# A change to a kernel

A Trainium2 kernel in raw Bass. Each change is traced through the code before it is run; then its result is given, and at the end why.

## The inputs

From the reference program:

~~~python
D_MODEL = 1024
BATCH = 1
SEQ = 512
DEPTH = 1
CHUNK = 64
HEAD_DIM = 64
SB_HEADS = 8
FOX_HEADS = 8
SB_WIDTH = SB_HEADS * HEAD_DIM
FOX_WIDTH = FOX_HEADS * HEAD_DIM
MIX_WIDTH = SB_WIDTH + FOX_WIDTH
FFN_HIDDEN = 2816
Q_BLOCK = 128
N_SUBLAYERS = 3
EPS = 1e-6
IN_COLS = 3 * SB_WIDTH + 4 * FOX_WIDTH + FOX_HEADS
kernel_name = 'hybrid_stickbreak_forgetting_macaron_block'
_drawn_inputs = setup_inputs
def setup_inputs(seed: int = 0) -> dict:
    key = jax.random.key(seed)
    ks = jax.random.split(key, 24)
    f32 = jnp.float32
    def nrm(k, shape, s):
        return jax.random.normal(k, shape, f32) * s
    def gain(k, shape):
        return 1.0 + 0.05 * jax.random.normal(k, shape, f32)
    d = D_MODEL
    return {
        'x': jax.random.normal(ks[0], (BATCH, SEQ, d), f32),
        'c': jax.random.normal(ks[1], (BATCH, d), f32),
        'w_ada': nrm(ks[2], (DEPTH, d, 3 * N_SUBLAYERS * d), 0.5 * d ** -0.5),
        'b_ada': nrm(ks[3], (DEPTH, 3 * N_SUBLAYERS * d), 0.02),
        'g_ffn1': gain(ks[4], (DEPTH, d)),
        'w_ffn1_up': nrm(ks[5], (DEPTH, d, 2 * FFN_HIDDEN), d ** -0.5),
        'w_ffn1_down': nrm(ks[6], (DEPTH, FFN_HIDDEN, d), FFN_HIDDEN ** -0.5),
        'g_mix': gain(ks[7], (DEPTH, d)),
        'w_in': nrm(ks[8], (DEPTH, d, IN_COLS), d ** -0.5),
        'b_forget': 2.0 + 0.5 * jax.random.normal(ks[9], (DEPTH, FOX_HEADS), f32),
        'g_fox_q': gain(ks[10], (DEPTH, HEAD_DIM)),
        'g_fox_k': gain(ks[11], (DEPTH, HEAD_DIM)),
        'g_sb_out': gain(ks[12], (DEPTH, SB_WIDTH)),
        'g_fox_out': gain(ks[13], (DEPTH, FOX_WIDTH)),
        'w_out': nrm(ks[14], (DEPTH, MIX_WIDTH, d), MIX_WIDTH ** -0.5),
        'g_ffn2': gain(ks[15], (DEPTH, d)),
        'w_ffn2_up': nrm(ks[16], (DEPTH, d, 2 * FFN_HIDDEN), d ** -0.5),
        'w_ffn2_down': nrm(ks[17], (DEPTH, FFN_HIDDEN, d), FFN_HIDDEN ** -0.5),
        'g_final': gain(ks[18], (d,)),
    }
def setup_inputs(seed=0):
    import zlib
    import numpy as np
    out = dict(_drawn_inputs(seed))
    spreads = {}
    factors = {'g_ffn1': 7.599,
     'g_mix': 3.992,
     'g_fox_q': 8.0,
     'g_fox_k': 8.0,
     'g_sb_out': 27.889,
     'g_fox_out': 42.478,
     'g_ffn2': 7.903}
    for name, (base, spread) in spreads.items():
        noise = np.random.default_rng([zlib.crc32(name.encode()), seed]).standard_normal(out[name].shape)
        drawn = base * np.exp(spread * noise) if base else spread * noise
        out[name] = __import__('jax').numpy.asarray(drawn.astype(out[name].dtype))
    for name, factor in factors.items():
        out[name] = (out[name] * factor).astype(out[name].dtype)
    return out
~~~

## The kernel

This version passes the check below. Parts that the changes do not touch are left out, as marked.

~~~python
from contextlib import ExitStack
import concourse.bass as bass
from concourse import mybir
ALU = mybir.AluOpType
ACT = mybir.ActivationFunctionType
F32 = mybir.dt.float32
F32R = mybir.dt.float32r
BF16 = mybir.dt.bfloat16
AX_X = mybir.AxisListType.X
EXP_LN_SET = "natural_log_exp_and_others"
P = 128
SEQ = 512
TB = SEQ // P
D = 1024
KC = D // P
FFN = 2816
FC = FFN // P
HD = 64
JOBS = 8
# ... lines 20 to 23 left out
WS = 1024
# ... lines 25 to 33 left out
T_MIX = T_DOWN1 + 3 * KC
N_MIX = 4 * 2 + 2 * JOBS + (JOBS - SBJ)
T_OUT = T_MIX + N_MIX
T_UP2 = T_OUT + KC
# ... lines 38 to 40 left out
SPLIT = 2
# ... lines 42 to 50 left out
def chunks():
# ... lines 52 to 56 left out
    for kind, n in order:
        out.append((kind, n, {"v": 0, "q": 0, "k": 1, "g": n % 2}[kind], tile))
        tile += 2 if kind == "v" else 1
    assert tile == T_MIX + N_MIX
    return out
CHUNKS = chunks()
PACE = 14
BEHIND = 3
# ... lines 65 to 71 stand in the diff
        spent[0] += array.get(step[0], 0)
    def banks_of(c):
        return (0, 1) if CHUNKS[c][0] == "v" else (CHUNKS[c][2],)
    def move(force=False):
        if not chains or (chains[0][0][0] == "stat" and not force and spent[0] - since["chain"] < LAG):
            return
        stage = chains[0].pop(0)
        emit(*stage)
        since["chain"] = spent[0]
        if stage[0] == "scale" and norms[stage[1]][2] is not None:
            for b in banks_of(norms[stage[1]][2]):
                since[b] = spent[0]
        if not chains[0]:
            chains.pop(0)
    def tick(force=False):
        if evacs:
            for b in banks_of(evacs[0][1]):
                since[b] = spent[0]
            emit(*evacs.pop(0))
        move(force)
    def head_norm(kind, n, chunk=None):
        m = len(norms)
        norms.append((kind, n, chunk))
# ... lines 95 to 108 stand in the diff
        if part == half == 0:
            if not force and (any(set(banks_of(c)) & set(banks_of(x)) for x in unread())
                              or any(spent[0] - since.get(b, -LAG) < LAG for b in banks_of(c))):
                return False
            while any(set(banks_of(c)) & set(banks_of(x)) for x in unread()):
                tick(True)
        queue.pop(0)
        emit("proj", tile + part, c, half)
        if half == 1:
            splits.append(("split", tile + part + SPLIT))
            if kind != "v" or part == 1:
                if kind in "qk" and n >= SBJ:
                    head_norm(kind, n, c)
                else:
                    evacs.append(("evac", c))
        return True
    def made_first(j):
        return ([("evac", c) for c, chunk in enumerate(CHUNKS) if chunk[0] in "qk" and chunk[1] == j < SBJ]
                + [("part", m) for m, norm in enumerate(norms) if norm[0] in "qk" and norm[1] == j])
    def split():
        for step in splits:
# ... lines 130 to 135 stand in the diff
        tick(True)
    tick(True)
    units = [(j, u) for j in range(JOBS) for u in range(5)]
    for p, (j, u) in enumerate(units):
        before = units[p - 1] if p else None
        due = min(total, at_start + PACE * (p + 1) // 10)
        while u == 0 and any(step in made_first(j) for step in evacs + [chain[-1] for chain in chains]):
            tick(True)
        emit("scores", j, u)
        emit("prep", j, u)
        move()
        if total - len(queue) < due:
            proj(total - len(queue) < due - BEHIND)
        decays = u == 4 and SBJ <= j + 1 < JOBS
        if decays:
            emit("decay", j + 1, 0)
        if u == 1 and j:
            emit("values", j - 1, 1)
            head_norm("o", j - 1)
        elif u == 4:
            emit("values", j, 0)
        move()
        if before:
            emit("turn", *before)
        emit("sum", j, u)
        split()
        if before:
            emit("unload", *before)
        emit("exp", j, u)
        tick()
        while total - len(queue) < due and proj(False):
            split()
            tick()
        if decays:
            emit("decay", j + 1, 1)
    emit("turn", *units[-1])
    emit("unload", *units[-1])
    emit("values", JOBS - 1, 1)
# ... lines 174 to 179 stand in the diff
def hybrid_block_kernel(
    nc: bass.Bass, x, c, w_ada, b_ada, g_ffn1, w_ffn1_up, w_ffn1_down, g_mix, w_in, b_forget,
    g_fox_q, g_fox_k, g_sb_out, g_fox_out, w_out, g_ffn2, w_ffn2_up, w_ffn2_down, g_final, out,
):
    ctx = ExitStack()
    with ctx:
        def sem(name):
# ... lines 187 to 203 left out
        w_hi = keep("w_hi", [P, SPLIT, WS], F32R)
        w_lo = keep("w_lo", [P, SPLIT, WS], F32R)
# ... lines 206 to 211 left out
        rowsel_f = keep("rowsel_f", [HD, JOBS])
        rowsel = keep("rowsel", [HD, JOBS], F32R)
# ... lines 214 to 218 left out
        gq8 = keep("gq8", [P, 1])
        b_f = keep("b_f", [JOBS, 1])
# ... lines 221 to 253 left out
        o_hi = keep("o_hi", [P, JOBS, SEQ], F32R)
        o_lo = keep("o_lo", [P, JOBS, SEQ], F32R)
        beyond = top[0]
        f_keys = keep("f_keys", [P, 2, SEQ])
        f_cum = keep("f_cum", [HD, SEQ], F32R)
# ... lines 259 to 263 left out
        wf_raw = at("wf_raw", [P, KC, JOBS], F32, beyond + 5 * SEQ * 4)
        assert top[0] <= 207 * 1024 and region + 2 * FC * SEQ * 4 + 2 * D * 4 + P * 8 <= 207 * 1024, top
        bank = [ctx.enter_context(nc.psum_tensor(f"bank{i}", [P, SEQ], F32)) for i in range(8)]
# ... lines 267 to 272 left out
        vec_zero, vec_in, fbias_in, wf_in = sem("vec_zero"), sem("vec_in"), sem("fbias_in"), sem("wf_in")
# ... lines 274 to 278 left out
        w_hi_done, w_lo_done, w_used = sem("w_hi_done"), sem("w_lo_done"), sem("w_used")
# ... lines 280 to 288 left out
        mix_zero = sem("mix_zero")
        wf_split, wf_split_hi, f_logit, f_act, f_dve = (
            sem("wf_split"), sem("wf_split_hi"), sem("f_logit"), sem("f_act"), sem("f_dve"))
# ... lines 292 to 301 left out
        nsq_done, stat_done, stat_read, nrstd_done, nrm_f32, nrm_gated, nrm_hi, nrm_lo = (
            sem("nsq_done"), sem("stat_done"), sem("stat_read"), sem("nrstd_done"), sem("nrm_f32"),
            sem("nrm_gated"), sem("nrm_hi"), sem("nrm_lo"))
# ... lines 305 to 316 left out
        def col(row, n=1):
            return vcol[:, row:row + n]
        R_BADA, R_G = 0, (NADA, NADA + KC, NADA + 2 * KC)
        R_GO = NADA + 3 * KC
        R_C = R_GO + JOBS
        R_GQ, R_GK = R_C + KC, R_C + KC + 1
        def tile8(buf, slot, k=KC):
            return buf[:, slot, 0:WS].rearrange("p (k n) -> p k n", k=KC)[:, 0:k, :]
# ... lines 325 to 336 left out
        def stage(p):
# ... lines 338 to 343 left out
        def norm_of(what, j):
            return [n for n, e in enumerate(NORMS) if e[0:2] == (what, j)][0]
        def chunk_read(ci):
            what, n, _, _ = CHUNKS[ci]
            if what == "v":
                return v_ready, 2 * n + 2
            if what == "g":
                return g_copy, n - SBJ + 1
            if n < SBJ:
                return qk_ready, 2 * n + 1 + int(what == "k")
            return nrm_f32, norm_of(what, n) + 1
# ... lines 355 to 369 left out
        def _(pool):
# ... lines 371 to 393 left out
            for p in range(ADA0):
                if ADA_ROLE[p] == "G":
                    pool.wait_ge(ada_first_in[p], 16)
                    by_cond(g, stage(p)).then_inc(ada_prod_pool, 1)
# ... lines 398 to 405 left out
            pool.wait_ge(w_used, T_MIX)
            for n, part in enumerate((v_hi[:, :, :, 1, :], v_lo[:, :, :, 1, :], pt_hi[:, :, ZERO_BLOCK, :],
                                      pt_lo[:, :, ZERO_BLOCK, :], f_cum[:])):
                g.memset(part.bitcast(F32), 0.0).then_inc(mix_zero, 1)
                pool.wait_ge(mix_zero, n + 1)
        @block.sync
        def _(sp):
# ... lines 413 to 423 left out
            def load_ada_first(p):
# ... lines 425 to 427 left out
                sp.dma_start(stage(p), ada_v[:, :, a * P:(a + 1) * P]).then_inc(ada_first_in[p], 16)
# ... lines 429 to 450 left out
            sp.dma_start(b_f[:], b_forget.rearrange("o h -> h o")).then_inc(fbias_in, 16)
            sp.dma_start(wf_raw[:], in_v[:, :, 7 * 512:7 * 512 + JOBS]).then_inc(wf_in, 16)
# ... lines 453 to 482 left out
            with sp.Fori(0, 2) as i:
                for n, (k0, nk) in enumerate(NAT_PARTS):
                    load_w(len(NAT_PARTS) * i + T_DOWN2 + n, n % RAW, tile2(w_raw, n % RAW)[:, 0:nk, :],
                           down_v[1][:, k0:k0 + nk, bass.ds(i * 512, 512)])
                    if n == RAW - 1:
                        sp.wait_ge(w_used, T_DOWN2)
# ... lines 489 to 495 left out
        def _(pe):
            mm = nc.tensor.matmul
            def three(dst, wh, wl, xh, xl, start, stop, skip=False):
                mm(dst, wh, xh, start=start, stop=False, skip_group_check=skip)
                mm(dst, wh, xl, start=False, stop=False, skip_group_check=skip)
                return mm(dst, wl, xh, start=False, stop=stop, skip_group_check=skip)
            def split_ready(t):
                pe.wait_ge(w_lo_done, t + 1)
# ... lines 504 to 510 left out
            def ada_column_first(p):
# ... lines 512 to 514 left out
                if ADA_ROLE[p] == "P":
                    pe.wait_ge(ada_first_in[p], 16)
                    for k in range(KC):
                        last = mm(b, stage(p)[:, k, :], cond[:, k:k + 1], start=k == 0, stop=k == KC - 1)
# ... lines 519 to 549 left out
            for k in range(KC):
# ... lines 551 to 554 left out
                for n in range(4):
                    hi, lo = (w_hi, w_lo) if n < SPLIT else (w2_hi, w2_lo)
                    if k == 0:
                        split_ready(n)
                    last = three(bank[2 * (n % 2) + n // 2][:], tile8(hi, n % 2)[:, k, :], tile8(lo, n % 2)[:, k, :],
                                 h_hi[:, k, :], h_lo[:, k, :], k == 0, k == KC - 1)
                    if k == KC - 1:
                        last.then_inc(w_used, 1)
            def up_pair(base, f, j, hid0, with_ada, first=False):
                for half in range(2):
                    split_ready(base + 2 * f + half)
                    if half == 0 and not first:
                        pe.wait_ge(hid_f32, hid0 + f - 1)
                    for k in range(KC):
                        last = three(bank[2 * half + j][:], tile8(w_hi, half)[:, k, :], tile8(w_lo, half)[:, k, :],
                                     h_hi[:, k, :], h_lo[:, k, :], k == 0, k == KC - 1)
                    last.then_inc(w_used, 1)
# ... lines 572 to 574 left out
            with pe.Fori(1, FC // 2) as i:
# ... lines 576 to 578 left out
            with pe.Fori(0, 2) as i:
                for j in range(4):
                    n = 4 * i + j
                    pe.wait_ge(x_upd, n + KC - 1)
                    for part, (k0, nk) in enumerate(DOWN_PARTS):
                        t = T_DOWN1 + 3 * j + part
                        split_ready(12 * i + t)
                        if part == 2:
                            pe.wait_ge(hid_done, FC)
                        for k in range(nk):
                            last = three(bank[j % 2][:], tile8(w_hi, t % 2)[:, k, :], tile8(w_lo, t % 2)[:, k, :],
                                         hid_hi[:, k0 + k, :], hid_lo[:, k0 + k, :],
                                         part == 0 and k == 0, k0 + k == FC - 1)
                        last.then_inc(w_used, 1)
                        if part:
                            a = 2 * j + part - 1
                            ada_column(8 * i + ADA_DOWN + a, a % 2)
            sum_squares(1)
            pe.wait_ge(wf_split, 1)
            pe.wait_ge(ada_out, NADA)
            for k in range(KC):
                pe.wait_ge(h_done, KC + k + 1)
# ... lines 601 to 607 stand in the diff
                kind = step[0]
                if kind == "proj":
                    _, t, ci, half = step
                    what, n, b, first_tile = CHUNKS[ci]
                    if half == 0:
                        split_ready(t)
                        if t == first_tile:
                            used = [last_on_bank[x] for x in ((0, 1) if what == "v" else (b,)) if x in last_on_bank]
                            for prior in sorted(set(used)):
                                pe.wait_ge(*chunk_read(prior))
                            for x in ((0, 1) if what == "v" else (b,)):
                                last_on_bank[x] = ci
                    if what == "v":
                        part = t - first_tile
                        for kk in range(2 * half, 2 * half + 2):
                            k = 4 * part + kk
                            for tb in range(TB):
                                dst = bank[tb // 2][:, (tb % 2) * 256:(tb % 2) * 256 + 256]
                                last = three(dst, h_hi[:, k, tb * P:(tb + 1) * P], h_lo[:, k, tb * P:(tb + 1) * P],
                                             tile4(w_hi, t % 2)[:, kk, :], tile4(w_lo, t % 2)[:, kk, :],
                                             k == 0 and tb % 2 == 0, k == KC - 1, skip=True)
                    else:
                        for k in range(4 * half, 4 * half + 4):
# ... lines 631 to 636 stand in the diff
                    unit = 5 * j + u
                    if u == 0:
                        if j < SBJ:
                            pe.wait_ge(qk_ready, 2 * j + 2)
                        else:
                            pe.wait_ge(nrm_lo, norm_of("k", j) + 1)
                    if unit >= 2:
                        pe.wait_ge(*z_read(unit - 2))
                    zb = bank[2 + unit % 2]
                    for h, i, c0 in UNITS[u]:
# ... lines 647 to 650 left out
                        three(zb[:, c0:c0 + n], q_h, q_l, k_h, k_l, True, False)
# ... lines 652 to 656 left out
                    last.then_inc(s_done, 1)
                elif kind == "turn":
                    _, j, u = step
                    unit = 5 * j + u
                    if j < SBJ:
                        pe.wait_ge(p_ready_sb, unit + 1)
                    else:
# ... lines 664 to 669 stand in the diff
                    last.then_inc(t_done, 1)
                elif kind == "values":
                    _, j, h = step
                    pe.wait_ge(pt_ready, 5 * j + (3 if h == 0 else 5))
                    pe.wait_ge(v_ready, 2 * (j // 2 + 1))
                    if j == 0 and h == 0:
                        pe.wait_ge(mix_zero, 5)
                    if h == 0 and j:
                        pe.wait_ge(nrm_f32, norm_of("o", j - 1) + 1)
                    slot, pl = (j // 2) % 2, j % 2
                    for kb in range(TB):
# ... lines 681 to 684 left out
                        last = three(bank[6][:, q0 * P:], vh, vl, ph, pl_, h == 0 and kb == 0,
                                     h == 1 and kb == TB - 1)
                    last.then_inc(pv_done, 1)
                elif kind == "stat":
# ... lines 689 to 694 left out
                elif kind == "decay":
                    _, j, h = step
                    if stats:
                        pe.wait_ge(stat_read, stats)
                    if j == SBJ and h == 0:
                        pe.wait_ge(f_dve, 4)
                    head = 2 * (j - SBJ) + h
# ... lines 702 to 711 stand in the diff
                        last = three(bank[j % 2][:], tile8(w_hi, j % 2)[:, k, :], tile8(w_lo, j % 2)[:, k, :],
                                     o_hi[:, k, :], o_lo[:, k, :], k == 0, k == KC - 1)
                    last.then_inc(w_used, 1)
            sum_squares(2)
            split_ready(T_UP2 + 1)
            for k in range(KC):
                pe.wait_ge(h_done, 2 * KC + k + 1)
                for half in range(2):
                    last = three(bank[2 * half][:], tile8(w_hi, half)[:, k, :], tile8(w_lo, half)[:, k, :],
                                 h_hi[:, k, :], h_lo[:, k, :], k == 0, k == KC - 1)
                    if k == KC - 1:
                        last.then_inc(w_used, 1)
            up_pair(T_UP2, 1, 1, FC, False, True)
            with pe.Fori(1, FC // 2) as i:
# ... lines 726 to 741 left out
            with pe.Fori(0, 2) as i:
                for n, (k0, nk) in enumerate(NAT_PARTS):
                    split_ready(len(NAT_PARTS) * i + T_DOWN2 + n)
                    for tb in range(TB):
                        if n == 0:
                            pe.wait_ge(scaled, (tb + 1) * i + 1)
                        for k in range(nk):
                            last = three(bank[tb][:], hid_hi[:, k0 + k, tb * P:(tb + 1) * P],
                                         hid_lo[:, k0 + k, tb * P:(tb + 1) * P],
                                         tile2(w_hi, n % 2)[:, k, :], tile2(w_lo, n % 2)[:, k, :],
                                         k0 + k == 0, k0 + k == FC - 1)
                        if n == len(NAT_PARTS) - 1:
                            last.then_inc(out_acc, 1)
                    if n < len(NAT_PARTS) - 1:
                        last.then_inc(w_used, 1)
        @block.scalar
        def _(act):
            a = nc.scalar.activation
            def split_hi(t, slot=None, raw=None, gate_used=True):
                s = t % SPLIT if slot is None else slot
                r = t % RAW if raw is None else raw
                act.wait_ge(w_in_sem[r], turns(t, r))
                if gate_used:
                    act.wait_ge(*(tile_used(t - SPLIT) if isinstance(t, int) else (w_used, t - SPLIT + 1)))
                a(w_hi[:, s, :], w_raw[:, r, :], ACT.Copy).then_inc(w_hi_done, 1)
# ... lines 767 to 769 left out
            for k in range(KC):
                act.wait_ge(x_turned, k + 1)
                a(xT[:, k, :], bank[k % 2][:], ACT.Copy).then_inc(x_upd, 1)
# ... lines 773 to 775 left out
                if k == 1:
                    act.wait_ge(vec_turned, 1)
                    a(vcol[:], bank[7][:, 0:P], ACT.Copy).then_inc(vec_cols, 1)
                    act.wait_ge(vec_cols, 1)
                    a(cond[:], col(R_C, KC), ACT.Exp, scale=-1.0).then_inc(cond_e, 1)
            def make_rstd(s):
                act.wait_ge(sum_done, s + 1)
                a(rstd[:], bank[3 if s == 2 else 6][:], ACT.Ln, bias=EPS, scale=1.0 / D).then_inc(ln_done, 1)
                act.wait_ge(ln_done, s + 1)
                a(rstd[:], rstd[:], ACT.Exp, scale=-0.5).then_inc(rstd_done, 1)
            def make_h_chunk(s, k):
                n = KC * s + k
                act.wait_ge(xn_done, n + 1)
                a(h_hi[:, k, :], tmp[:, k % 4, :], ACT.Identity,
                  bias=ada[:, 3 * KC * s + k:3 * KC * s + k + 1]).then_inc(h_hi_done, 1)
# ... lines 791 to 793 left out
            def ada_bias(n, slot):
                act.wait_ge(ada_col, n + 1)
                a(ada[:, bass.ds(n, 1)], bank[4 + slot][:, 0:1], ACT.Identity,
                  bias=vcol[:, bass.ds(n, 1)]).then_inc(ada_out, 1)
            def ada_bias_first(k):
                act.wait_ge(ada_col, 2 * k + 2)
                for half in range(2):
                    n = KC * half + k
                    a(ada[:, n:n + 1], bank[4 + k % 2][:, half:half + 1], ACT.Identity,
                      bias=col(R_BADA + n)).then_inc(ada_out, 1)
                act.wait_ge(ada_out, 2 * k + 2)
                a(amp[:, k:k + 1], ada[:, KC + k:KC + k + 1], ACT.Identity, scale=col(R_G[0] + k),
                  bias=col(R_G[0] + k)).then_inc(amp_done, 1)
            def split_first(t):
                act.wait_ge(w_in_sem[t], 16)
                hi = w_hi if t < SPLIT else w2_hi
                a(hi[:, t % SPLIT, :], w_raw[:, t, :], ACT.Copy).then_inc(w_hi_done, 1)
# ... lines 811 to 830 left out
            def hidden_high(f, j, hid0):
                act.wait_ge(hid_f32, hid0 + f + 1)
                a(hid_hi[:, bass.ds(f, 1), :], tmp_b[:, j:j + 1, :], ACT.Copy).then_inc(hid_hi_done, 1)
            def ffn_up(base, hid0, with_ada):
                nc.scalar.preload_act_table_set("silu_and_others")
                if with_ada:
                    for j in range(2):
                        act.wait_ge(w_used, base + 2 * j + 1)
# ... lines 839 to 845 left out
                with act.Fori(1, FC // 2) as i:
# ... lines 847 to 849 left out
            with act.Fori(0, 2) as i:
                for j in range(4):
                    for part in range(3):
                        t = T_DOWN1 + 3 * j + part
                        split_hi(12 * i + t + SPLIT, (t + SPLIT) % SPLIT, (t + SPLIT) % RAW)
                        if part:
                            m = 2 * j + part - 1
                            ada_bias(8 * i + ADA_DOWN + m, m % 2)
                    n = 4 * i + j
                    act.wait_ge(x_upd, n + KC + 1)
                    act.wait_ge(sq_added, n + KC)
                    a(tmp_a[:, j % 2:j % 2 + 1, :], xT[:, bass.ds(n, 1), :], ACT.Square).then_inc(sq_done, 1)
# ... lines 862 to 879 stand in the diff
            for step in STEPS:
# ... lines 881 to 886 stand in the diff
                    act.wait_ge(w_used, tile + (2 if what == "v" else 1))
                    if what == "v":
                        if n >= 2:
                            act.wait_ge(pv_done, 4 * n - 4)
                        for half in range(2):
                            a(v_hi[:, n % 2, 4 * half:4 * half + 4, 0:3:2, :],
                              bank[half][:].rearrange("p (t h d) -> p t h d", h=2, d=HD), ACT.Copy)\
                                .then_inc(chunk_hi, 1)
                            n_hi += 1
                    elif what == "g":
                        act.wait_ge(g_copy, gates + 1)
                        a(sig[:, n % 2, :], sig[:, n % 2, :], ACT.Exp, scale=-1.0).then_inc(g_exp, 1)
                        act.wait_ge(g_exp, gates + 1)
                        a(sig[:, n % 2, :], sig[:, n % 2, :], ACT.Ln, bias=1.0).then_inc(g_ln, 1)
                        act.wait_ge(g_ln, gates + 1)
                        a(sig[:, n % 2, :], sig[:, n % 2, :], ACT.Exp, scale=-1.0).then_inc(g_ready, 1)
                        gates += 1
                    else:
                        if n >= 2:
                            act.wait_ge(s_done, 5 * (n - 1))
                        a(qk_hi[:, n % 2, int(what == "k"), :], bank[b][:], ACT.Copy,
                          scale=0.125 if what == "q" else 1.0).then_inc(chunk_hi, 1)
                        n_hi += 1
                elif kind == "square":
                    m = step[1]
                    what, n, ci = NORMS[m]
                    if what == "o":
                        act.wait_ge(pv_done, 2 * n + 2)
                    else:
                        act.wait_ge(w_used, CHUNKS[ci][3] + 1)
# ... lines 917 to 923 stand in the diff
                    stats += 1
                    act.wait_ge(stat_done, stats)
                    if m:
                        act.wait_ge(nrm_f32, m)
                    a(rstd[:], bank[7][:], ACT.Ln, bias=EPS).then_inc(stat_read, 1)
                    act.wait_ge(stat_read, stats)
                    a(rstd[:], rstd[:], ACT.Exp, scale=-0.5).then_inc(nrstd_done, 1)
                elif kind == "part":
                    m = step[1]
                    what, n, ci = NORMS[m]
                    if what == "o":
# ... lines 935 to 938 left out
                        a(o_hi[:, n, :], nrm[:], ACT.Copy, scale=col(R_GO + n)).then_inc(nrm_hi, 1)
                    else:
                        act.wait_ge(nrm_f32, m + 1)
                        act.wait_ge(s_done, 5 * (n - 1))
                        a(qk_hi[:, n % 2, int(what == "k"), :], nrm[:], ACT.Copy,
                          scale=gq8[:] if what == "q" else col(R_GK)).then_inc(nrm_hi, 1)
                elif kind == "decay":
                    _, j, h = step
# ... lines 947 to 950 left out
                    a(f_keys[:, h, :], bank[7][:], ACT.Copy).then_inc(stat_read, 1)
                elif kind == "prep" and step[1] < SBJ:
# ... lines 953 to 957 left out
                    a(buf, bank[2 + unit % 2][:], ACT.Abs).then_inc(abs_done, 1)
                    act.wait_ge(abs_done, unit + 1)
                    a(buf, buf, ACT.Exp, scale=-1.0).then_inc(eneg_done, 1)
                    act.wait_ge(eneg_done, unit + 1)
                    a(buf, buf, ACT.Ln, bias=1.0).then_inc(e_ready, 1)
                elif kind == "prep":
                    _, j, u = step
# ... lines 965 to 968 left out
                    for s, (h, i, c0) in enumerate(UNITS[u]):
                        seg = buf[:, c0:c0 + (i + 1) * P]
                        last = a(seg, seg, ACT.Exp, bias=small[:, 4 * (unit % 2) + s:4 * (unit % 2) + s + 1],
                                 accum_out=small[:, 8 + 4 * (unit % 2) + s:9 + 4 * (unit % 2) + s])
                    last.then_inc(exp_done, 1)
                elif kind == "exp" and step[1] < SBJ:
                    unit = 5 * step[1] + step[2]
                    act.wait_ge(d_ready, unit + 1)
                    a(tmp_b[:, unit % 2, :], tmp_b[:, unit % 2, :], ACT.Exp).then_inc(p_ready_sb, 1)
                elif kind == "unload":
                    _, j, u = step
                    unit = 5 * j + u
                    act.wait_ge(t_done, unit + 1)
                    for h, dst, src in turned(u):
                        if j:
                            act.wait_ge(pv_done, 2 * (j - 1) + h + 1)
                        last = a(pt_hi[:, h, dst, :], blocks(bank[4 + unit % 2], src), ACT.Copy)
                    last.then_inc(pt_hi_done, 1)
            with act.Fori(0, KC // 4) as i:
                for j in range(4):
                    split_hi(4 * i + j + T_OUT + SPLIT, j % SPLIT, (j + SPLIT) % RAW)
# ... lines 990 to 997 left out
            for h in range(2):
                act.wait_ge(row_done, h + 1)
                a(gate_row[:, h * 512:(h + 1) * 512], bank[4 + h][:], ACT.Copy).then_inc(row_copied, 1)
            for n in range(2 * TB):
                act.wait_ge(x2_turned, n + 1)
                a(x2_nat[:, n // 2, (n % 2) * 512:(n % 2) * 512 + 512], bank[6 + n % 2][:], ACT.Copy)\
# ... lines 1004 to 1015 left out
            for part in (len(NAT_PARTS) - 2, len(NAT_PARTS) - 1):
                down_tiles(0, [part])
# ... lines 1018 to 1020 left out
            for tb in range(TB):
                square_out(1, tb)
                act.wait_ge(ms_done, tb + 1)
                a(small[:, 28 + tb:29 + tb], small[:, 24 + tb:25 + tb], ACT.Ln, bias=EPS, scale=1.0 / D)\
                    .then_inc(fln_done, 1)
                act.wait_ge(fln_done, tb + 1)
                a(small[:, 24 + tb:25 + tb], small[:, 28 + tb:29 + tb], ACT.Exp, scale=-0.5).then_inc(frstd_done, 1)
        @block.vector
        def _(dve):
            v = nc.vector
            def split_lo(t, slot=None, raw=None):
                s = t % SPLIT if slot is None else slot
                r = t % RAW if raw is None else raw
                dve.wait_ge(w_hi_done, t + 1)
                v.tensor_tensor(w_lo[:, s, :], w_raw[:, r, :], w_hi[:, s, :].bitcast(F32), ALU.subtract)\
# ... lines 1036 to 1039 left out
            def reduce_tile(acc, tile):
                return v.tensor_reduce(acc, tile.rearrange("p k n -> p n k"), AX_X, ALU.add).then_inc(ada_red, 1)
            def ada_first_tile(p):
                if ADA_ROLE[p] == "P":
                    return
                if ADA_ROLE[p] == "D":
                    dve.wait_ge(ada_first_in[p], 16)
                    by_cond(v, stage(p)).then_inc(ada_prod_dve, 1)
# ... lines 1048 to 1055 left out
            def coefficients(s, hi):
                dve.wait_ge(ada_out, hi)
                v.scalar_tensor_tensor(amp[:], ada[:, (3 * s + 1) * KC:(3 * s + 2) * KC], 1.0, col(R_G[s], KC),
                                       ALU.add, ALU.mult).then_inc(coef, 1)
# ... lines 1060 to 1066 left out
            def h_low(n):
                s, k = divmod(n, KC)
                dve.wait_ge(h_hi_done, n + 1)
                v.scalar_tensor_tensor(h_lo[:, k, :], tmp[:, k % 4, :], ada[:, 3 * KC * s + k:3 * KC * s + k + 1],
                                       h_hi[:, k, :].bitcast(F32), ALU.add, ALU.subtract).then_inc(h_done, 1)
# ... lines 1072 to 1078 left out
            def split_first_lo(t):
                dve.wait_ge(w_hi_done, t + 1)
                hi, lo = (w_hi, w_lo) if t < SPLIT else (w2_hi, w2_lo)
                v.tensor_tensor(lo[:, t % SPLIT, :], w_raw[:, t, :], hi[:, t % SPLIT, :].bitcast(F32), ALU.subtract)\
                    .then_inc(w_lo_done, 1)
            for k in range(KC):
# ... lines 1085 to 1087 left out
                elif k < KC - 1:
                    dve.wait_ge(sq_added, k)
                    v.tensor_tensor(ssum[:], ssum[:], tmp_a[:, k % 2, :], ALU.add).then_inc(sq_added, 1)
                if k == 1:
                    dve.wait_ge(cond_e, 1)
                    v.tensor_scalar(cond[:], cond[:], 1.0, None, ALU.add).then_inc(cond_1, 1)
# ... lines 1094 to 1097 left out
                    v.tensor_tensor(cond[:], cond[:], col(R_C, KC), ALU.mult).then_inc(cond_ready, 1)
# ... lines 1099 to 1120 left out
            def hidden(base, f, j, hid0, first):
                dve.wait_ge(silu_done, hid0 + f + 1)
                dve.wait_ge(w_used, base + 2 * f + 2)
                if not first:
                    dve.wait_ge(hid_done, hid0 + f - 1)
                v.tensor_tensor(tmp_b[:, j, :], tmp_a[:, j, :], bank[2 + j][:], ALU.mult).then_inc(hid_f32, 1)
            def hidden_low(f, j, hid0):
                dve.wait_ge(hid_hi_done, hid0 + f + 1)
                v.tensor_tensor(hid_lo[:, bass.ds(f, 1), :], tmp_b[:, j:j + 1, :],
                                hid_hi[:, bass.ds(f, 1), :].bitcast(F32), ALU.subtract).then_inc(hid_done, 1)
# ... lines 1131 to 1137 left out
            def ffn_up(base, hid0, with_ada):
# ... lines 1139 to 1147 left out
                with dve.Fori(1, FC // 2) as i:
# ... lines 1149 to 1157 left out
            def add_squares(s, n, j):
                dve.wait_ge(sq_zero, s)
                dve.wait_ge(sq_done, n + KC * s)
                dve.wait_ge(sq_added, n + KC + (KC + 1) * (s - 1))
                v.tensor_tensor(ssum[:], ssum[:], tmp_a[:, (j + 1) % 2, :], ALU.add).then_inc(sq_added, 1)
            dve.wait_ge(wf_in, 16)
            dve.wait_ge(wf_zero, 2)
            v.tensor_copy(wf_hi[:, :, 0:JOBS], wf_raw[:]).then_inc(wf_split_hi, 1)
            dve.wait_ge(wf_split_hi, 1)
            v.tensor_tensor(wf_lo[:, :, 0:JOBS], wf_raw[:], wf_hi[:, :, 0:JOBS].bitcast(F32), ALU.subtract)\
# ... lines 1168 to 1170 left out
            v.tensor_scalar(gate[:], ada[:, g0:g0 + KC], 0.5, None, ALU.mult).then_inc(gacc_done, 1)
            start_squares(1)
            dve.wait_ge(gacc_done, 1)
            with dve.Fori(0, 2) as i:
                for j in range(4):
                    n = 4 * i + j
                    for part in range(3):
                        t = T_DOWN1 + 3 * j + part
                        if part < 2:
# ... lines 1180 to 1208 stand in the diff
                    if what == "v":
                        for half in range(2):
                            n_hi += 1
                            dve.wait_ge(chunk_hi, n_hi)
                            dst = (n % 2, slice(4 * half, 4 * half + 4), slice(0, 3, 2))
                            v.tensor_tensor(v_lo[:, dst[0], dst[1], dst[2], :],
                                            bank[half][:].rearrange("p (t h d) -> p t h d", h=2, d=HD),
                                            v_hi[:, dst[0], dst[1], dst[2], :].bitcast(F32), ALU.subtract)\
                                .then_inc(v_ready, 1)
                    elif what == "g":
                        dve.wait_ge(w_used, tile + 1)
# ... lines 1220 to 1222 left out
                    else:
                        n_hi += 1
                        dve.wait_ge(chunk_hi, n_hi)
                        v.scalar_tensor_tensor(qk_lo[:, n % 2, int(what == "k"), :], bank[b][:],
                                               0.125 if what == "q" else 1.0,
                                               qk_hi[:, n % 2, int(what == "k"), :].bitcast(F32),
                                               ALU.mult, ALU.subtract).then_inc(qk_ready, 1)
                elif kind == "scale":
                    m = step[1]
                    what, n, ci = NORMS[m]
                    dve.wait_ge(nrstd_done, m + 1)
                    if m:
                        dve.wait_ge(nrm_lo, m)
                    else:
                        dve.wait_ge(f_dve, 4)
                    src = bank[6 if what == "o" else CHUNKS[ci][2]]
                    v.tensor_tensor(nrm[:], src[:], rstd[:], ALU.mult).then_inc(nrm_f32, 1)
                    dve.wait_ge(nrm_f32, m + 1)
                    if what == "o":
                        if n >= SBJ:
                            dve.wait_ge(g_ready, n - SBJ + 1)
                            v.tensor_tensor(nrm[:], nrm[:], sig[:, n % 2, :], ALU.mult).then_inc(nrm_gated, 1)
                            dve.wait_ge(nrm_gated, n - SBJ + 1)
                elif kind == "part":
                    m = step[1]
                    what, n, ci = NORMS[m]
                    if what == "o":
                        dve.wait_ge(nrm_hi, m + 1)
                        v.scalar_tensor_tensor(o_lo[:, n, :], nrm[:], col(R_GO + n), o_hi[:, n, :].bitcast(F32),
                                               ALU.mult, ALU.subtract).then_inc(nrm_lo, 1)
                    else:
                        dve.wait_ge(nrm_hi, m + 1)
                        v.scalar_tensor_tensor(qk_lo[:, n % 2, int(what == "k"), :], nrm[:],
                                               gq8[:] if what == "q" else col(R_GK),
                                               qk_hi[:, n % 2, int(what == "k"), :].bitcast(F32),
                                               ALU.mult, ALU.subtract).then_inc(nrm_lo, 1)
                elif kind == "prep":
                    _, j, u = step
# ... lines 1261 to 1267 left out
                    else:
# ... lines 1269 to 1274 left out
                        for s, (h, i, c0) in enumerate(UNITS[u]):
                            n = (i + 1) * P
                            last = v.tensor_tensor_reduce(
                                out=buf[:, c0:c0 + n], in0=zb[:, c0:c0 + n], in1=f_keys[:, h, 0:n], scale=1.0,
                                scalar=-3.0e38, op0=ALU.subtract, op1=ALU.max, accum_out=small[:, s0 + s:s0 + s + 1])
# ... lines 1280 to 1282 left out
                        v.tensor_scalar(small[:, s0:s0 + ns], small[:, s0:s0 + ns], -1.0, None, ALU.mult)\
                            .then_inc(zf_ready, 1)
                elif kind == "sum" and step[1] < SBJ:
                    _, j, u = step
# ... lines 1287 to 1290 left out
                    for h, i, c0 in UNITS[u]:
                        n = (i + 1) * P
                        back = slice(c0 + n - 1, c0 - 1 if c0 else None, -1)
                        last = v.tensor_tensor_scan(buf[:, back], tmp_a[:, unit % 2, back], buf[:, back],
                                                    0.0, ALU.add, ALU.add)
                    last.then_inc(scan_done, 1)
                    dve.wait_ge(scan_done, unit + 1)
                    v.tensor_tensor(buf, zb[:], buf, ALU.subtract).then_inc(d_ready, 1)
                elif kind == "sum":
                    _, j, u = step
# ... lines 1301 to 1306 left out
                    for s, (h, i, c0) in enumerate(UNITS[u]):
                        seg = buf[:, c0:c0 + (i + 1) * P]
                        last = v.tensor_scalar(seg, seg, small[:, s0 + s:s0 + s + 1], None, ALU.mult)
                    last.then_inc(p_ready_fx, 1)
                elif kind == "unload":
                    _, j, u = step
                    unit = 5 * j + u
                    dve.wait_ge(pt_hi_done, unit + 1)
                    for h, dst, src in turned(u):
                        last = v.tensor_tensor(pt_lo[:, h, dst, :], blocks(bank[4 + unit % 2], src),
                                               pt_hi[:, h, dst, :].bitcast(F32), ALU.subtract)
                    last.then_inc(pt_ready, 1)
            g1 = 5 * KC
            start_squares(2)
            v.tensor_copy(gate[:], ada[:, g1:g1 + KC]).then_inc(gacc_done, 1)
            dve.wait_ge(gacc_done, 2)
            with dve.Fori(0, KC // 4) as i:
# ... lines 1324 to 1334 stand in the diff
            g2 = 8 * KC
            v.tensor_scalar(gate[:], ada[:, g2:g2 + KC], 0.5, None, ALU.mult).then_inc(scaled, 1)
            dve.wait_ge(scaled, 1)
            dve.wait_ge(w_used, T_DOWN2)
            for k in range(KC):
                v.tensor_scalar(diag[:, k, :], ident[:], gate[:, k:k + 1], None, ALU.mult).then_inc(diag_done, 1)
            def finish(i, tb):
# ... lines 1342 to 1344 left out
                elif tb >= 2:
                    dve.wait_ge(x3_done, tb - 1)
                v.tensor_tensor(tmp_a[:, tb % 2, :], bank[tb][:], gate_row[:, i * 512:(i + 1) * 512], ALU.mult)\
# ... lines 1348 to 1350 left out
                v.tensor_tensor(half, tmp_a[:, tb % 2, :], half, ALU.add).then_inc(x3_done, 1)
# ... lines 1352 to 1361 left out
            for tb in range(TB):
                finish(1, tb)
                dve.wait_ge(ssq_done, TB + tb + 1)
                v.tensor_tensor(small[:, 24 + tb:25 + tb], small[:, 16 + tb:17 + tb], small[:, 20 + tb:21 + tb],
                                ALU.add).then_inc(ms_done, 1)
                dve.wait_ge(frstd_done, tb + 1)
                v.scalar_tensor_tensor(x2_nat[:, tb, :], x2_nat[:, tb, :], small[:, 24 + tb:25 + tb], gfin_row[:],
                                       ALU.mult, ALU.mult).then_inc(y_done, 1)
# ... lines 1370 to 1372 left out
def kernel(**inputs):
# ... lines 1374 to 1379 left out
    for name in _INS:
        a = _np.ascontiguousarray(inputs[name])
        arrays[f"in_{name}_dram"] = a
        args.append(nc.dram_tensor(f"in_{name}_dram", a.shape, _mybir.dt.from_np(a.dtype), kind="ExternalInput").ap())
    for i, (shape, dtype) in enumerate(_OUTS):
        dt = _mybir.dt.from_np(_np.dtype(dtype))
        args.append(nc.dram_tensor(f"out_{i}_dram", shape, dt, kind="ExternalOutput").ap())
# ... lines 1387 to 1389 left out
~~~

## The check

Each version is built for the chip and then run in the instruction-level simulator with its race detector on. The run must end, and the outputs must be finite and agree with the reference within bounds. A version can fail by a data race, a semaphore race, a deadlock, NaN or inf, wrong values, a read of memory that it has not written, or a refusal by the build. The simulator fills memory that was never written with NaN and refuses most reads of bytes that still belong to an earlier tile.

## Change 1, to the kernel above

~~~diff
--- before.py
+++ after.py
@@ -65,7 +65,7 @@
 LAG = 6
 def mixer_steps():
     steps, norms, chains, evacs, splits = [], [], [], [], []
-    array = {"proj": 12, "scores": 4, "values": 4, "turn": 2}
+    array = {"proj": 12, "out": 12, "scores": 4, "values": 4, "turn": 2}
     spent, since = [0], {}
     def emit(*step):
         steps.append(step)
@@ -95,14 +95,23 @@
         chains.append([("square", m), ("stat", m), ("scale", m), ("part", m)])
     queue = [(c, part, half) for c, chunk in enumerate(CHUNKS)
              for part in range(2 if chunk[0] == "v" else 1) for half in range(2)]
+    queue += [("out", n, k0) for k0 in (0, 4) for n in range(2)]
     at_start = 8
     total = len(queue)
     def unread():
         return ([c for _, c in evacs]
                 + [norms[chain[0][1]][2] for chain in chains
-                   if norms[chain[0][1]][2] is not None and chain[0][0] != "part"])
+                   if chain[0][0] != "forget" and norms[chain[0][1]][2] is not None and chain[0][0] != "part"])
     def proj(force=True):
         c, part, half = queue[0]
+        if c == "out":
+            if not force and (evacs or spent[0] - since.get(("tile", T_OUT + part), -LAG) < LAG):
+                return False
+            while evacs:
+                tick(True)
+            emit("out", part, half, min(half + 4, KC - 1))
+            queue.pop(0)
+            return True
         kind, n, _, tile = CHUNKS[c]
         if half == 0 and not force and spent[0] - since.get(("tile", tile + part), -LAG) < LAG:
             return False
@@ -130,6 +139,7 @@
             emit(*step)
             since["tile", step[1]] = spent[0]
         splits.clear()
+    chains.append([("forget", n) for n in range(6)])
     for _ in range(at_start):
         proj()
         split()
@@ -174,6 +184,8 @@
     head_norm("o", JOBS - 1)
     while chains or evacs:
         tick(True)
+    for n in range(2):
+        emit("out", n, KC - 1, KC)
     assert not queue
     return steps, norms
 STEPS, NORMS = mixer_steps()
@@ -601,7 +613,6 @@
                 last = three(bank[5][:], wf_hi[:, k, :], wf_lo[:, k, :], h_hi[:, k, :], h_lo[:, k, :],
                              k == 0, k == KC - 1)
             last.then_inc(f_logit, 1)
-            pe.wait_ge(f_act, 1)
             stats = 0
             last_on_bank = {}
             for step in STEPS:
@@ -631,6 +642,17 @@
                             last = three(bank[b][:], tile8(w_hi, t % 2)[:, k, :], tile8(w_lo, t % 2)[:, k, :],
                                          h_hi[:, k, :], h_lo[:, k, :], k == 0, k == KC - 1)
                     if half == 1:
+                        last.then_inc(w_used, 1)
+                elif kind == "out":
+                    _, n, k0, k1 = step
+                    if k0 == 0:
+                        split_ready(T_OUT + n)
+                        pe.wait_ge(*chunk_read(last_on_bank[n]))
+                    pe.wait_ge(nrm_lo, norm_of("o", k1 - 1) + 1)
+                    for k in range(k0, k1):
+                        last = three(bank[n][:], tile8(w_hi, n)[:, k, :], tile8(w_lo, n)[:, k, :],
+                                     o_hi[:, k, :], o_lo[:, k, :], k == 0, k == KC - 1)
+                    if k1 == KC:
                         last.then_inc(w_used, 1)
                 elif kind == "scores":
                     _, j, u = step
@@ -664,6 +686,8 @@
                         pe.wait_ge(p_ready_fx, unit - 5 * SBJ + 1)
                     if unit >= 2:
                         pe.wait_ge(pt_ready, unit - 1)
+                    elif unit == 1:
+                        pe.wait_ge(f_act, 1)
                     for b in range(4):
                         last = nc.tensor.transpose(bank[4 + unit % 2][:, b * P:(b + 1) * P],
                                                    tmp_b[:, unit % 2, b * P:(b + 1) * P], ident[:])
@@ -702,10 +726,9 @@
                     mm(bank[7][:], rowsel[:, head:head + 1].broadcast_to([HD, P]), f_cum[:], start=True, stop=True)\
                         .then_inc(stat_done, 1)
                     stats += 1
-            pe.wait_ge(nrm_lo, len(NORMS))
-            with pe.Fori(0, KC // 4) as i:
-                for j in range(4):
-                    n = 4 * i + j
+            with pe.Fori(1, KC // 2) as i:
+                for j in range(2):
+                    n = 2 * i + j
                     pe.wait_ge(x_upd, n + 2 * KC - 1)
                     split_ready(n + T_OUT)
                     for k in range(KC):
@@ -862,18 +885,7 @@
             nc.scalar.preload_act_table_set(EXP_LN_SET)
             make_rstd(1)
             make_h(1)
-            act.wait_ge(f_logit, 1)
-            act.wait_ge(fbias_in, 16)
             f_z, f_e = ssum[0:JOBS, :], nrm[0:JOBS, :]
-            a(f_z, bank[5][0:JOBS, :], ACT.Identity, bias=b_f[:]).then_inc(f_act, 1)
-            act.wait_ge(f_act, 1)
-            a(f_e, f_z, ACT.Abs).then_inc(f_act, 1)
-            act.wait_ge(f_act, 2)
-            a(f_e, f_e, ACT.Exp, scale=-1.0).then_inc(f_act, 1)
-            act.wait_ge(f_act, 3)
-            a(f_e, f_e, ACT.Ln, bias=1.0).then_inc(f_act, 1)
-            act.wait_ge(f_dve, 3)
-            a(f_cum[0:JOBS, :], f_e, ACT.Copy).then_inc(f_act, 1)
             stats = 0
             n_hi = 0
             gates = 0
@@ -881,6 +893,23 @@
                 kind = step[0]
                 if kind == "split":
                     split_hi(step[1])
+                elif kind == "forget":
+                    if step[1] == 0:
+                        act.wait_ge(f_logit, 1)
+                        act.wait_ge(fbias_in, 16)
+                        a(f_z, bank[5][0:JOBS, :], ACT.Identity, bias=b_f[:]).then_inc(f_act, 1)
+                    elif step[1] == 1:
+                        act.wait_ge(f_act, 1)
+                        a(f_e, f_z, ACT.Abs).then_inc(f_act, 1)
+                        act.wait_ge(f_act, 2)
+                        a(f_e, f_e, ACT.Exp, scale=-1.0).then_inc(f_act, 1)
+                    elif step[1] == 2:
+                        act.wait_ge(f_act, 3)
+                        a(f_e, f_e, ACT.Ln, bias=1.0).then_inc(f_act, 1)
+                    elif step[1] == 4:
+                        act.wait_ge(f_dve, 3)
+                        act.wait_ge(mix_zero, 5)
+                        a(f_cum[0:JOBS, :], f_e, ACT.Copy).then_inc(f_act, 1)
                 elif kind == "evac":
                     ci = step[1]
                     what, n, b, tile = CHUNKS[ci]
@@ -917,7 +946,7 @@
                     if m:
                         act.wait_ge(stat_done, stats)
                     else:
-                        act.wait_ge(f_dve, 3)
+                        act.wait_ge(f_dve, 4)
                     a(ssum[:], bank[6 if what == "o" else CHUNKS[ci][2]][:], ACT.Square).then_inc(nsq_done, 1)
                 elif kind == "stat":
                     m = step[1]
@@ -1180,29 +1209,32 @@
                             m = 2 * j + part
                             ada_tile(8 * i + ADA_DOWN + m, m % 2)
                         split_lo(12 * i + t + SPLIT, (t + SPLIT) % SPLIT, (t + SPLIT) % RAW)
+                    add_squares(1, n, j)
                     dve.wait_ge(w_used, 12 * i + T_DOWN1 + 3 * j + 3)
                     v.scalar_tensor_tensor(xT[:, bass.ds(n, 1), :], bank[j % 2][:].rearrange("p (o s) -> p o s", o=1),
                                            gate[:, bass.ds(n, 1)], xT[:, bass.ds(n, 1), :], ALU.mult, ALU.add)\
                         .then_inc(x_upd, 1)
-                    add_squares(1, n, j)
             coefficients(1, 6 * KC)
             normed(1)
-            dve.wait_ge(mix_zero, 5)
-            dve.wait_ge(f_act, 4)
             f_z, f_e = ssum[0:JOBS, :], nrm[0:JOBS, :]
-            v.tensor_scalar(f_z, f_z, 0.0, None, ALU.min).then_inc(f_dve, 1)
-            dve.wait_ge(f_dve, 1)
-            v.tensor_scalar(gq8[:], col(R_GQ), 0.125, None, ALU.mult).then_inc(f_dve, 1)
-            v.tensor_tensor_scan(f_e, f_z, f_e, 0.0, ALU.add, ALU.subtract).then_inc(f_dve, 1)
-            dve.wait_ge(f_dve, 3)
-            dve.wait_ge(f_act, 5)
-            v.tensor_tensor(f_cum[32:32 + JOBS, :], f_e, f_cum[0:JOBS, :].bitcast(F32), ALU.subtract)\
-                .then_inc(f_dve, 1)
             n_hi = 0
             for step in STEPS:
                 kind = step[0]
                 if kind == "split":
                     split_lo(step[1])
+                elif kind == "forget":
+                    if step[1] == 3:
+                        dve.wait_ge(f_act, 4)
+                        v.tensor_scalar(f_z, f_z, 0.0, None, ALU.min).then_inc(f_dve, 1)
+                        dve.wait_ge(f_dve, 1)
+                        v.tensor_scalar(gq8[:], col(R_GQ), 0.125, None, ALU.mult).then_inc(f_dve, 1)
+                        v.tensor_tensor_scan(f_e, f_z, f_e, 0.0, ALU.add, ALU.subtract).then_inc(f_dve, 1)
+                    elif step[1] == 5:
+                        dve.wait_ge(mix_zero, 5)
+                        dve.wait_ge(f_dve, 3)
+                        dve.wait_ge(f_act, 5)
+                        v.tensor_tensor(f_cum[32:32 + JOBS, :], f_e, f_cum[0:JOBS, :].bitcast(F32), ALU.subtract)\
+                            .then_inc(f_dve, 1)
                 elif kind == "evac":
                     ci = step[1]
                     what, n, b, tile = CHUNKS[ci]
@@ -1324,11 +1356,11 @@
                 for j in range(4):
                     n = 4 * i + j
                     split_lo(n + T_OUT + SPLIT, j % SPLIT, (j + SPLIT) % RAW)
+                    add_squares(2, n, j)
                     dve.wait_ge(w_used, n + T_OUT + 1)
                     v.scalar_tensor_tensor(xT[:, bass.ds(n, 1), :], bank[j % 2][:].rearrange("p (o s) -> p o s", o=1),
                                            gate[:, bass.ds(n, 1)], xT[:, bass.ds(n, 1), :], ALU.mult, ALU.add)\
                         .then_inc(x_upd, 1)
-                    add_squares(2, n, j)
             coefficients(2, 9 * KC)
             normed(2)
             ffn_up(T_UP2, FC, False)
~~~

### Trace

1. Hunks in order.
- `array` gains `"out": 12`; schedule pacing only.
- `queue` gains four entries ("out", n, k0): (0,0), (1,0), (0,4), (1,4); `unread` skips forget chains; `proj` emits "out" steps.
- A chain `("forget", 0..5)` becomes the first chain.
- After the last norm: `("out", 0, 7, 8)`, `("out", 1, 7, 8)`.
- PE: `pe.wait_ge(f_act, 1)` leaves the start of the mixer.
- PE: new "out" step; banks 0 and 1, w_hi/w_lo slots 0 and 1, o_hi/o_lo, w_lo_done, nrm_lo, w_used.
- PE: "turn" of unit 1 waits `f_act >= 1` (bank 5).
- PE: the out loop becomes `Fori(1, 4)` by 2; `wait_ge(nrm_lo, len(NORMS))` goes.
- ACT: the forget block moves into steps 0, 1, 2, 4; step 4 gains `mix_zero >= 5`.
- ACT: square of m = 0 waits `f_dve >= 4` in place of 3.
- DVE: `add_squares(1, n, j)` moves above the xT update; the forget block moves into steps 3 and 5.
- DVE: `add_squares(2, n, j)` moves above the xT update.

2. Does `add_squares` wait on a square that needs the update now behind it? It reads `tmp_a[:, (j + 1) % 2, :]`, the slot of chunk n-1, since ACT writes chunk n into `j % 2`. It waits `sq_done >= n + KC*s`. For s = 1, n = 0: 8, the squares of phase 0. For n = 1: 9, the square of chunk 0, which waits `x_upd >= 9`, given by update 0, earlier on DVE. For n = 7: 15, square of chunk 6, needing `x_upd >= 15`, update 6. No square of chunk n is required, so no cycle. ACT's own order per j is splits, ada_bias, square(n); square(n-1) precedes the splits of trip n, and DVE's `split_lo` of trip n already needs those.

3. The overwrite of tmp_a. ACT's square n waits `sq_added >= n + KC`, and add_squares(1, n) waits `sq_added >= n + KC` before adding one. So square n waits for add(n-1), which read slot n % 2 (j-1+1). Both waits are unchanged and the add only comes earlier. For s = 2 the thresholds are `n + 16` and `n + 17`; the ACT lines of that phase are left out. The DVE side reads the same chunk n-1 slot, and the square of chunk n-1 depends on update n-1, which remains ahead.

4. Where the forget stages land. `move` pops one stage per call; the LAG test concerns only "stat". The loop of `at_start = 8` trips calls `tick(True)` each trip, so stages 0 to 5 are emitted within the first six trips, or sooner through forced ticks in `proj`. Chains are served first in, first out, so every square and scale follows forget 5; decay does too, since it is emitted in the unit loop, after those trips. `move` touches `norms[stage[1]]` only for "scale"; `made_first` compares `chain[-1]`, a tuple. In `unread` the "forget" test comes first and short-circuits the `norms` index.

5. Cycle among forget steps? Forget 0 on ACT waits `f_logit` (PE before the steps) and `fbias_in`. Forget 3 on DVE waits `f_act >= 4` (steps 0 to 2: counts 1, 3, 4). Forget 4 waits `f_dve >= 3` and `mix_zero >= 5`; pool waits `w_used >= T_MIX`, reached by the down projection. Forget 5 waits `f_act >= 5`. No wait points to a later step of the common list.

6. Aliases: f_z is ssum[0:8], f_e is nrm[0:8]. ACT writes f_z after `make_rstd(1)`, which waited `sum_done`, and after `f_logit`; both precede as before. The last reads are forget 3 (f_z) and forget 5 (f_e, f_dve = 4). Square m = 0 overwrites ssum behind `f_dve >= 4`; scale m = 0 overwrites nrm behind `dve.wait_ge(f_dve, 4)`. f_cum is memset by pool, and both writers now wait `mix_zero >= 5`; decay reads it behind `f_dve >= 4`. gq8 is read in "part" behind nrm_f32, itself behind that count.

7. Waits removed with the old blocks. PE's `f_act >= 1` guarded bank 5. In the steps, proj uses banks 0 and 1, scores 2 and 3, values 6, stat and decay 7, turn `4 + unit % 2`. Unit 1 is the first writer of bank 5 and carries the wait. DVE's early `mix_zero >= 5` is the suspicious one: pool memsets `v_hi[:, :, :, 1, :]`, `v_lo[..., 1, :]` and the ZERO_BLOCK parts. Evacs before forget 5 write `0:3:2`, indices 0 and 2, disjoint from index 1. Their readers on PE wait `mix_zero >= 5` at values (0, 0). If v_lo overlays the hidden buffer, the evac is behind `chunk_hi`, `w_used` and PE's proj, which follow the down matmuls.

8. Timing of the out steps. CHUNKS gives 16 + 32 + 2(8 - SBJ) entries; N_MIX and g chunks for n >= SBJ fit SBJ = 4, so 56, and total = 60. `due = min(60, 8 + 14(p+1)//10)`: due 57 at p = 34 (8 + 49), 58 at p = 35, 59 at p = 36, 60 at p = 37 (8 + 53). Entry 56 is thus emitted no earlier than unit (6, 4).
Out (n, 0, 4) waits norm ("o", 3), created at (4, 1) and finished long before.

9. The risk is out (n, 4, 7): it waits `nrm_lo >= norm_of("o", 6) + 1`. `head_norm("o", 6)` is called at p = 36 (j = 7, u = 1). If the out step precedes that chain's "stat" in PE's order, PE waits on a matmul behind it. Entry 58 needs due >= 59, so p >= 36. At p = 36 the early `proj` comes before head_norm. It emits entry 58 only if 56 and 57 were both out by p = 35.

10. Run it by hand. At p = 36 the chain gets square at the second `move()`, and `tick()` tries stat, which needs `spent - since["chain"] >= 6`; only a turn (2) lies between, so stat stays. The closing `while ... proj(False)` then emits any out entry below due 59 when evacs is empty and the tile's split is 6 old. Entries 58 and 59 test tiles T_OUT and T_OUT+1, the same as 56 and 57. Their splits follow the last two mixer tiles (tile + SPLIT), and each emitted proj or out adds 12 to spent. Once 56 and 57 pass, 58 passes at once. With the queue near pace, entry 58 is emitted at p = 36, before ("stat", m) of ("o", 6).

11. Could the queue lag enough? Stat comes at p = 37 at the earliest (scores 4 plus turn 2 gives 6 at the first move), scale at the second move, part at the tick. Entry 58 would have to wait for the closing loop of p = 37. A lag above BEHIND = 3 is forced, so at the p = 36 early call at least 56 entries are out afterwards, and the closing loop drains 56, 57, 58 unless an evac or a fresh split blocks it. `tick()` just before empties an evac. The `order` list is left out, so the queue's lag is not fixed by the printed lines.

12. Consequence in the likely case: PE stalls at `nrm_lo` for ("o", 6); its part needs nrm_f32, nrstd_done, stat_done, and the stat matmul stands later in PE's queue.

13. Remaining places. PSUM groups on banks 0 and 1 start at k = 0, stop at k = 7, and no proj follows. w_used order stays T_OUT, T_OUT+1, then n = 2..7 with slot j = n % 2 and `x_upd >= n + 15`, update n-2.

14. The moved adds, the forget chain and bank 5 close. The out step for k = 4..6 has no guard in `proj` that the ("o", 6) chain has been emitted, and the pacing places it at unit (7, 1), ahead of that norm's stat. The forecast is a deadlock on PE at the `nrm_lo` wait.

Verdict before the run: it deadlocks (chance of passing: 22 in 100).

### Result

The version deadlocked.

~~~text
DeadlockException: Deadlock detected!
simulate(): machine quiescent with 24 timeline(s) still parked — deadlock:
  core 0 I-3298: parked on SemWait { wait: SyncWait { sync_type: semaphore, id: 202, ant_name: Some("nrm_lo"), wait_mode: sem_ge_imm, wait_value: Some(15), wait_reg: None }, receive_overhead_ns: 29 }
  core 0 I-5318: parked on SemWait { wait: SyncWait { sync_type: semaphore, id: 194, ant_name: Some("pv_done"), wait_mode: sem_ge_imm, wait_value: Some(14), wait_reg: None }, receive_overhead_ns: 4 }
  core 0 I-6807: parked on SemWait { wait: SyncWait { sync_type: semaphore, id: 192, ant_name: Some("pt_hi_done"), wait_mode: sem_ge_imm, wait_value: Some(36), wait_reg: None }, receive_overhead_ns: 7 }
[cut]
~~~

## Trying a fix

Step 9 found it. `nrm_lo` 15 is PE's wait for norm 14, ("o", 6); `pv_done` 14 needs ("values", 6, 1), behind it on PE; `pt_hi_done` 36 is DVE's wait for unit 35. The list is cut. The repair must hold each out entry until that norm's "part" is emitted.

~~~diff
--- before.py
+++ after.py
@@ -106,4 +106,6 @@
         c, part, half = queue[0]
         if c == "out":
+            if not any(step[0] == "part" and norms[step[1]][0:2] == ("o", min(half + 4, KC - 1) - 1) for step in steps):
+                return False
             if not force and (evacs or spent[0] - since.get(("tile", T_OUT + part), -LAG) < LAG):
                 return False
@@ -185,4 +187,6 @@
     while chains or evacs:
         tick(True)
+    while queue:
+        proj()
     for n in range(2):
         emit("out", n, KC - 1, KC)
~~~

With "part" of ("o", 6) ahead in the common list, the `nrm_lo` wait points only backwards. The two held entries likely go out in the closing loop of unit (7, 2); otherwise the final drain issues them before k = 7, so the queue assertion holds. The PSUM and `w_used` order stays. The remaining risk is a fault the deadlock hid, in the left-out lines of the following output loop. That weighs moderately. Chance of passing: 74 in 100.

The patched version passed the check.

The pass confirms that the `nrm_lo` wait was the only fault the check could show; the patched version was not run on a chip. The patch cures it: each "out" entry now stands behind its norm's "part" in the common list. Only early issue of k = 4..6 is given up, an order that could not run. Whether the drain emitted anything is not shown. Ending those entries after k = 5 and leaving k = 6 to the closing steps, so that they wait only for ("o", 5), is another place to mend; it was not run.

## Why change 1 failed

PE, ACT and DVE each walk STEPS in order, so a wait is safe if all that it needs stands in earlier steps, and it never ends if its producer needs a step that stands behind the wait on the same engine. Here PE waited for a count that needs its own later values (6, 1); the rule comes from the code. Before the change these matmuls ran after all steps, behind `pe.wait_ge(nrm_lo, len(NORMS))`. A chip would hang too (not run): the Trainium skill, "Debugging Trainium Hangs", names unsatisfiable semaphore waits as a cause.

The trace in hindsight. Steps 8 and 9 decided it: the `due` values 57, 58, 59, 60 recount correctly, and step 9 found the unguarded wait.

Step 10 is false in placing the emission: "The closing `while ... proj(False)` then emits". With `pv_done` short of 14, values (6, 1) lies behind PE's wait, so entry 58 came from the early `proj` at p = 36, the case step 9 raised. Step 12 therefore names the stat matmul, while the first missing link is values (6, 1).

Step 11 rested on the left-out `order` list; the result settles that the queue was on pace. Its bound "Stat comes at p = 37 at the earliest" is false in general: an out step in the closing loop of p = 36 adds 12 to `spent`, and the `tick()` after it can release the stat. Its "at least 56 entries" does not follow either, since the early call forces only one entry per unit. SBJ = 4 in step 8 was inferred, and the awaited count agrees with it.

The pass of the patched version bears out step 14 on the moved adds, the forget chain and bank 5 as far as the check reaches.

To carry over. When a step that waits on a producer moves into a paced step list that several engines walk in order, check that the producer needs no step that stands behind the wait on the waiting engine, neither directly nor through the order of another engine's steps. Emitting the waiting step after the producer's last step is enough when the producer's own waits also point backwards, and it must hold on the forced path too. Work out the first unit at which pacing releases it and compare that with where the producer is emitted.
